# A change to a kernel

A Trainium2 kernel in Tile. Each change is traced through the code before it is run; then its result is given, and at the end why.

## The inputs

From the reference program:

~~~python
D_MODEL = 1024
BATCH = 1
SEQ = 512
DEPTH = 2
N_MEM = 256
BLOCK_Q = 128
MIX_WIDTH = D_MODEL
MEM_WIDTH = D_MODEL // 4
MAIN_WIDTH = MIX_WIDTH - MEM_WIDTH
MEM_HEADS = 4
MEM_DIM = MEM_WIDTH // MEM_HEADS
MLA_V = 64
MLA_HEADS = MAIN_WIDTH // MLA_V
MLA_NOPE = 64
MLA_ROPE = 32
MLA_QK = MLA_NOPE + MLA_ROPE
Q_LORA = 384
KV_LORA = 256
ROPE_THETA = 10000.0
MAX_POS_OFFSET = 4096
FOX_DIM = 64
FOX_HEADS = MAIN_WIDTH // FOX_DIM
EPS = 1e-6
N_A = (DEPTH + 1) // 2
N_B = DEPTH // 2
A_IN = Q_LORA + KV_LORA + MLA_ROPE + MEM_WIDTH + MIX_WIDTH
B_IN = 3 * MAIN_WIDTH + FOX_HEADS + MEM_WIDTH + MIX_WIDTH
DEPTH_2 = 1
CHUNK = 64
SSD_HEADS = 16
SSD_HEAD_DIM = 64
SSD_INNER = SSD_HEADS * SSD_HEAD_DIM
SSD_GROUPS = 2
SSD_STATE = 128
SSD_CONV = 4
SSD_SCAN_CHUNK = CHUNK
CONV_DIM = SSD_INNER + 2 * SSD_GROUPS * SSD_STATE
SB_HEADS = 16
SB_HEAD_DIM = 64
SB_INNER = SB_HEADS * SB_HEAD_DIM
SB_BLOCK = 128
N_BRANCH = 2
IN_COLS = sum(IN_SIZES)
_drawn_inputs = setup_inputs
def setup_inputs(seed=0):
    out = dict(first_inputs(seed))
    for name, value in second_inputs(seed + 1).items():
        if name != "x":
            out[name + "_2"] = value
    return out
def setup_inputs(seed=0):
    import zlib
    import numpy as np
    out = dict(_drawn_inputs(seed))
    spreads = {}
    factors = {'norm_post': 4.422,
     'mem_norm': 7.424,
     'q_norm_a': 6.038,
     'kv_norm_a': 3.917,
     'b_gate_2': 46.847,
     'conv_b_2': 17.932,
     'd_skip_2': 139.691,
     'norm_pre_2': 4.692,
     'dt_bias_2': 2.819,
     'a_log_2': 3.979,
     'ssd_norm_2': 23.935,
     'norm_post_2': 7.132}
    for name, (base, spread) in spreads.items():
        noise = np.random.default_rng([zlib.crc32(name.encode()), seed]).standard_normal(out[name].shape)
        drawn = base * np.exp(spread * noise) if base else spread * noise
        out[name] = __import__('jax').numpy.asarray(drawn.astype(out[name].dtype))
    for name, factor in factors.items():
        out[name] = (out[name] * factor).astype(out[name].dtype)
    return out
~~~

## The kernel

This version passes the check below. Parts that the changes do not touch are left out, as marked.

~~~python
from contextlib import ExitStack
import numpy as np
import concourse.bass as bass
import concourse.tile as tile
from concourse import mybir
from concourse._compat import with_exitstack
F32 = mybir.dt.float32
F32R = mybir.dt.float32r
I32 = mybir.dt.int32
AF = mybir.ActivationFunctionType
ALU = mybir.AluOpType
AX = mybir.AxisListType
S = 512
D = 1024
M = 256
KT = 8
P = 128
EPS = 1e-6
BIG = float(2.0 ** 100)
OFF = {0: 0, 1: 512, 3: 896, 2: 1024}
BANKS = ((0, 512), (512, 512), (1024, 256))
NPK = 1280
SV = {}
# ... lines 24 to 31 left out
NSV = _n
CT = {}
# ... lines 34 to 40 left out
NCT = _n
@with_exitstack
def tile_kernel(ctx: ExitStack, tc: tile.TileContext, I, out, tap=None):
    nc = tc.nc
    V, A, G, T, SY = nc.vector, nc.scalar, nc.gpsimd, nc.tensor, nc.sync
    cp = ctx.enter_context(tc.tile_pool(name="cp", bufs=1))
    wp = ctx.enter_context(tc.tile_pool(name="wp", bufs=3))
    pg = ctx.enter_context(tc.tile_pool(name="pg", bufs=55))
    wk = ctx.enter_context(tc.tile_pool(name="wk", bufs=2))
    sm = ctx.enter_context(tc.tile_pool(name="sm", bufs=4))
    ps = ctx.enter_context(tc.tile_pool(name="ps", bufs=2, space=bass.MemoryType.PSUM))
    uid = [0]
    def nm(s):
        uid[0] += 1
        return f"{s}{uid[0]}"
    def page(dt=F32):
        return pg.tile([P, S], dt, tag="page", name=nm("page"))
    def tmp(dt=F32):
        return wk.tile([P, S], dt, tag="tmp", name=nm("tmp"), bufs=6)
    def bank(tag, bufs):
        return ps.tile([P, 512], F32, tag=tag, name=nm(tag), bufs=bufs)
    def pj():
        return bank("pj", 2)
    def at():
        return bank("at", 5)
    def pvb():
        return bank("pv", 1)
    def small(n=4, dt=F32):
        return sm.tile([P, n], dt, tag=f"small{n}", name=nm("sm"), bufs=12)
    def mm(o, l, r, start, stop, skip=False):
        if skip:
            T.matmul(o, l, r, start=start, stop=stop, skip_group_check=True)
        else:
            T.matmul(o, l, r, start=start, stop=stop)
    def tt(o, a, b, op, eng=None):
        (eng or V).tensor_tensor(o, a, b, op=op)
    def stt(o, a, s, b, op0, op1):
        V.scalar_tensor_tensor(o, a, s, b, op0=op0, op1=op1)
    def hi(o, a, scale=1.0):
        A.activation(o, a, AF.Copy, scale=scale)
    def lo(o, a, h, scale=None, eng=None):
        if scale is None:
            tt(o, a, h.bitcast(F32), ALU.subtract, eng)
        else:
            stt(o, a, scale, h.bitcast(F32), ALU.mult, ALU.subtract)
    ct = cp.tile([P, NCT], F32, name="ct")
    sv = cp.tile([P, NSV], F32, name="sv")
    def svc(name, k=0):
        c = SV[name] + k
        return sv[:, c:c + 1]
    def c_(name, w):
        c = CT[name]
        return ct[:, c:c + w]
    def load_h(src):
        ts_ = [page() for _ in range(KT)]
        for k in range(KT):
            SY.dma_start(ts_[k], src[:, k * S:(k + 1) * S])
        return ts_
    hT = load_h(I["x"])
    SY.dma_start(sv, I["sv"])
    SY.dma_start(ct, I["ct"])
    pos_i = wk.tile([P, S], I32, tag="tmp", name="pos_i", bufs=6)
    SY.dma_start(pos_i, I["pos"])
    memT = [page() for _ in range(4)]
    for k in range(4):
        SY.dma_start(memT[k], I["mem"][:, k * S:(k + 1) * S])
    ident = c_("ident", P)
    cmask = c_("cmask", S)
    ones = cp.tile([P, P], F32, name="ones")
    G.memset(ones, 1.0)
    zeros = cp.tile([P, 64], F32, name="zeros")
    G.memset(zeros, 0.0)
    identR = cp.tile([P, P], F32R, name="identR")
    A.activation(identR, ident, AF.Copy)
    sbmaskR = cp.tile([P, P], F32R, name="sbmaskR")
    A.activation(sbmaskR, c_("sbmask", P), AF.Copy)
    negtriR = cp.tile([P, P], F32R, name="negtriR")
    A.activation(negtriR, c_("negtri", P), AF.Copy)
    negoneR = cp.tile([P, P], F32R, name="negoneR")
    A.activation(negoneR, ones, AF.Copy, scale=-1.0)
    VZ = []
    for i in range(3):
        pair = []
        for w in range(2):
            t = cp.tile([P, 4, 192], F32R, name=f"vz{i}_{w}")
# ... lines 126 to 129 left out
    def vz_next():
        v = VZ[vzi[0] % 3]
        vzi[0] += 1
        return v
    def vz_out(t, j0, nj):
        return t.rearrange("p j (a b) -> p j a b", b=64)[:, j0:j0 + nj, 0:3:2, :]
    wcount = [0]
    def wunit(src, n=1024):
        raw = wp.tile([P, 1024], F32, tag="wr", name=nm("wr"), bufs=3)
        h = wp.tile([P, 1024], F32R, tag="wh", name=nm("wh"), bufs=2)
        l = wp.tile([P, 1024], F32R, tag="wl", name=nm("wl"), bufs=2)
        SY.dma_start(raw[:, :n], src)
        hi(h[:, :n], raw[:, :n])
        wcount[0] += 1
        lo(l[:, :n], raw[:, :n], h[:, :n], eng=G if wcount[0] % 3 else V)
        return h, l
    def fm(po, w, X, nk=KT, base=0, stride=P, m=P, n=S):
        h, l = w
        XH, XL = X
        for k in range(nk):
            mm(po[:m, :n], h[:, base + k * stride: base + k * stride + m], XH[k][:, :n], k == 0, False)
        for k in range(nk):
            mm(po[:m, :n], l[:, base + k * stride: base + k * stride + m], XH[k][:, :n], False, False)
        for k in range(nk):
            mm(po[:m, :n], h[:, base + k * stride: base + k * stride + m], XL[k][:, :n], False, k == nk - 1)
    def proj(src, X, n=S):
        po = pj()
        fm(po, wunit(src), X, n=n)
        return po
    def rnorm(ss, n, ntok):
        nb = ntok // P
        po = pj()
        for j in range(nb):
            mm(po[:, j:j + 1], ss[:, j * P:(j + 1) * P], ones[:, 0:1], True, True)
        v = small(4)[:, :nb]
        V.tensor_scalar(v, po[:, :nb], 1.0 / n, EPS, op0=ALU.mult, op1=ALU.add)
        yi = small(4, I32)[:, :nb]
        V.tensor_scalar(yi, v.bitcast(I32), 1, None, op0=ALU.logical_shift_right)
        y = small(4, I32)[:, :nb]
        V.tensor_scalar(y, yi, -1.0, 1597463007.0, op0=ALU.mult, op1=ALU.add)
        y = y.bitcast(F32)
        for _ in range(3):
            a = small(4)[:, :nb]
            tt(a, y, y, ALU.mult)
            b = small(4)[:, :nb]
            stt(b, a, -0.5, v, ALU.mult, ALU.mult)
            y2 = small(4)[:, :nb]
            stt(y2, b, 1.5, y, ALU.add, ALU.mult)
            y = y2
        return y
    def bcast(r, ntok):
        nb = ntok // P
        d = tmp()
        d3 = d.rearrange("p (j q) -> p j q", q=P)[:, :nb]
        tt(d3, ident.unsqueeze(1).to_broadcast([P, nb, P]), r.unsqueeze(2).to_broadcast([P, nb, P]), ALU.mult)
        po = pj()
        mm(po[:, :ntok], ones, d[:, :ntok], True, True)
        return po
    def sumsq(tiles, ntok=S, src_psum=None):
        ss = None
        for t in tiles:
            q = tmp()
            A.activation(q[:, :ntok], t, AF.Square)
            if ss is None:
                ss = q
            else:
                tt(ss[:, :ntok], ss[:, :ntok], q[:, :ntok], ALU.add)
        return ss
    def normed(tiles, rb, gname, ntok=S):
        XH, XL = [], []
        for k, t in enumerate(tiles):
            f = tmp()[:, :ntok]
            stt(f, t, svc(gname, k), rb[:, :ntok], ALU.mult, ALU.mult)
            h, l = page(F32R), page(F32R)
            hi(h[:, :ntok], f)
            lo(l[:, :ntok], f, h[:, :ntok], eng=G if k % 2 else V)
            XH.append(h)
            XL.append(l)
        return XH, XL
    def q_stack(po, scale=1.0):
        t = wk.tile([P, 2, S], F32R, tag="qs", name=nm("qs"), bufs=2)
        hi(t[0:64, 0], po[0:64], scale)
        hi(t[64:128, 1], po[64:128], scale)
        stt(t[64:128, 0], po[0:64], scale, t[0:64, 0].bitcast(F32), ALU.mult, ALU.subtract)
        stt(t[0:64, 1], po[64:128], scale, t[64:128, 1].bitcast(F32), ALU.mult, ALU.subtract)
        return t
    def k_dup(po, n=S, scale=None):
        hl = wk.tile([P, 2, S], F32R, tag="hl", name=nm("hl"), bufs=1)
        t = wk.tile([P, 2, 2, S], F32R, tag="kd", name=nm("kd"), bufs=2)
        hi(hl[:, 0, :n], po[:, :n], scale or 1.0)
        lo(hl[:, 1, :n], po[:, :n], hl[:, 0, :n], scale=scale)
        for a in range(2):
            for b in range(2):
                SY.dma_start(t[64 * b:64 * b + 64, a, :, :n].bitcast(F32), hl[64 * a:64 * a + 64, :, :n].bitcast(F32))
        return t
    def v_tm(srcs, X, nj, ncol_half=4):
        ws = [wunit(s) for s in srcs]
        XH, XL = X
        slots = [vz_next(), vz_next()]
        for j0 in range(0, nj, 2):
            po = pj()
            for j in (j0, j0 + 1):
                o = po[:, (j - j0) * 256:(j - j0) * 256 + 256]
                tk = slice(j * P, (j + 1) * P)
                for ps_, (x, wi) in enumerate(((XH, 0), (XH, 1), (XL, 0))):
                    for k in range(KT):
                        w = ws[k // 4][wi][:, (k % 4) * 256:(k % 4) * 256 + 256]
                        mm(o, x[k][:, tk], w, ps_ == 0 and k == 0, ps_ == 2 and k == KT - 1)
            p4 = po.rearrange("p (j a b) -> p j a b", j=2, b=64)
            for p2 in range(2):
                zh, zl = slots[p2]
                src = p4[:, :, 2 * p2:2 * p2 + 2, :]
                hi(vz_out(zh, j0, 2), src)
                lo(vz_out(zl, j0, 2), src, vz_out(zh, j0, 2))
        return slots
    def softmax_T(scores, scale, causal):
        mx, nb, l, rl = small(4), small(4), small(4), small(4)
        if causal:
            p3, p02, p1 = page(), page(), page()
            pt = (p02[:, 0:128], p1[:, 0:256], p02[:, 128:512], p3)
        else:
            p01, p23 = page(), page()
            pt = (p01[:, :M], p01[:, M:], p23[:, :M], p23[:, M:])
        sb = None
        for i in (3, 2, 1, 0) if causal else range(4):
            n = (i + 1) * P if causal else M
            if causal:
                if i != 0:
                    sb = at()
                if i == 2:
                    s2 = sb
                sp = (s2[:, 384:512] if i == 0 else sb[:, :n])
            else:
                if i % 2 == 0:
                    sb = at()
                sp = sb[:, (i % 2) * M:(i % 2) * M + M]
            scores(i, sp, n)
            p = pt[i]
            if causal:
                V.tensor_tensor_reduce(p, sp, cmask[:, S - n:], op0=ALU.add, op1=ALU.max,
                                       accum_out=mx[:, i:i + 1], scale=1.0, scalar=-3.0e38)
                src = p
            else:
                V.tensor_reduce(mx[:, i:i + 1], sp, axis=AX.X, op=ALU.max)
                src = sp
            V.tensor_scalar(nb[:, i:i + 1], mx[:, i:i + 1], -scale, None, op0=ALU.mult)
            A.activation(p, src, AF.Exp, bias=nb[:, i:i + 1], scale=scale, accum_out=l[:, i:i + 1])
            V.reciprocal(rl[:, i:i + 1], l[:, i:i + 1])
            V.tensor_scalar(p, p, rl[:, i:i + 1], None, op0=ALU.mult)
        PH, PL = [], []
        if causal:
            groups = (((2,), 2, 256), ((1, 3), 1, 512), ((0,), 0, 512))
        else:
            groups = (((0,), 0, 512), ((1,), 1, 512))
        for js, bi, w in groups:
            tb = at()
            for j in js:
                for i in range(j if causal else 0, 4):
                    c = OFF[j] + (i - j) * P - bi * 512 if causal else i * P
                    T.transpose(tb[:, c:c + P], pt[i][:, j * P:(j + 1) * P], ident)
            h, l2 = page(F32R), page(F32R)
            hi(h[:, :w], tb[:, :w])
            lo(l2[:, :w], tb[:, :w], h[:, :w])
            PH.append(h)
            PL.append(l2)
        if causal:
            PH.reverse()
            PL.reverse()
        return PH, PL
    def pv_acc(pv, vz, a, PH, PL, causal, first, last):
        zh, zl = vz
        js = range(4) if causal else range(2)
        seq = []
        for j in js:
            if causal:
                bi, c, w, q0 = OFF[j] // 512, OFF[j] % 512, S - j * P, j * P
            else:
                bi, c, w, q0 = j, 0, S, 0
            vs = slice(64 * a, 64 * a + P)
            for z, p in ((zh, PH), (zl, PH), (zh, PL)):
                seq.append((pv[:, q0:q0 + w], z[:, j, vs], p[bi][:, c:c + w]))
        for n, (o, l, r) in enumerate(seq):
            mm(o, l, r, first and n == 0, last and n == len(seq) - 1)
    def gated(pv, sg2):
        f = tmp()
        stt(f, pv, 0.5, sg2, ALU.mult, ALU.mult)
        h, l = page(F32R), page(F32R)
        hi(h, f)
        lo(l, f, h, eng=G)
        return h, l
    def silu2(po, o=None):
        t = tmp()
        A.activation(t, po, AF.Tanh, scale=0.5)
        o = o or page()
        stt(o, t, 1.0, po, ALU.add, ALU.mult)
        return o
    pos_f = tmp()
    V.tensor_copy(pos_f, pos_i)
    rope = []
    for w in ("a", "b"):
# ... lines 330 to 332 left out
        V.tensor_scalar(kk, u, 12582912.0, None, op0=ALU.add)
        V.tensor_scalar(kk, kk, 12582912.0, None, op0=ALU.subtract)
# ... lines 335 to 341 left out
        if w == "a":
            G.memset(r[0:64], 1.0)
        else:
            G.memset(r[64:128], 1.0)
        rope.append(r)
    mem_t = [memT[k // 2][:, (k % 2) * M:(k % 2) * M + M] for k in range(KT)]
    ss = sumsq(mem_t, M)
    rb = bcast(rnorm(ss, D, M), M)
    mn = [page(F32R) for _ in range(8)]
    MX = tuple([mn[4 * w + k // 2][:, (k % 2) * M:(k % 2) * M + M] for k in range(KT)] for w in range(2))
    for k in range(KT):
        f = tmp()[:, :M]
        stt(f, mem_t[k], svc("memn", k), rb[:, :M], ALU.mult, ALU.mult)
        hi(MX[0][k], f)
        lo(MX[1][k], f, MX[0][k])
    hsave = [tc.dram_tile([P, KT * S], F32, name=f"hsave{i}") for i in range(2)]
    def residual(X, wsrc, gname, src, dst):
        os, ss = [], None
        hT = load_h(src)
        for n in range(KT):
            po = proj(wsrc[n], X)
            o = page()
            A.activation(o, po, AF.Copy)
            q = tmp()
            A.activation(q, po, AF.Square)
            if ss is None:
                ss = q
            else:
                tt(ss, ss, q, ALU.add)
            os.append(o)
        rb = bcast(rnorm(ss, D, S), S)
        for k in range(KT):
            stt(os[k], os[k], svc(gname, k), rb, ALU.mult, ALU.mult)
            tt(os[k], hT[k], os[k], ALU.add)
            SY.dma_start(dst[:, k * S:(k + 1) * S], os[k])
        return os
    def prenorm(hT, gname):
        ss = sumsq(hT)
        rb = bcast(rnorm(ss, D, S), S)
        return normed(hT, rb, gname)
    def mem_attention(layer, qsrc, X, Y, sg):
        km = []
        for p2 in range(2):
            po = proj(I["wm"][layer * 4 + p2], MX, n=M)
            km.append(k_dup(po, M))
        vm = v_tm([I["wm"][layer * 4 + 2], I["wm"][layer * 4 + 3]], MX, 2)
        for p2 in range(2):
            qs = q_stack(proj(qsrc[p2], X))
            pv = pvb()
            for a in range(2):
                def scores(i, sp, n):
                    mm(sp, qs[:, a, i * P:(i + 1) * P], km[p2][:, a, 0, :M], True, False)
                    mm(sp, qs[:, a, i * P:(i + 1) * P], km[p2][:, a, 1, :M], False, True)
                PH, PL = softmax_T(scores, 0.125, False)
                pv_acc(pv, vm[p2], a, PH, PL, False, a == 0, a == 1)
            Y[6 + p2] = gated(pv, sg[6 + p2])
    X = prenorm(hT, "pre0")
    if tap:
        for k in range(KT):
            tap(f"xa{k}", X[0][k].bitcast(F32))
    cq = []
    for n in range(3):
        o = page()
        A.activation(o, proj(I["wa"][n], X), AF.Copy)
        cq.append(o)
    ckv = []
    for n in range(2):
        o = page()
        A.activation(o, proj(I["wa"][3 + n], X), AF.Copy)
        ckv.append(o)
    po = pj()
    fm(po, wunit(I["wkr"], 512), X, stride=64, m=64)
    kr = tmp()
    tt(kr[0:64], po[0:64], rope[1][0:64], ALU.mult)
    po = pj()
    mm(po, c_("fold", P)[0:64], kr[0:64], True, True)
    krh = [page(F32R), page(F32R)]
    hi(krh[0], po)
    lo(krh[1], po, krh[0])
    def k_slots():
        kt = [wk.tile([P, 2, 2, S], F32R, tag="kd", name=f"ks{i}", bufs=2) for i in range(2)]
        return [kt[i // 2][:, i % 2] for i in range(4)]
    sg = [silu2(proj(I["wa"][7 + n], X)) for n in range(8)]
    Y = [None] * 8
    mem_attention(0, [I["wa"][5], I["wa"][6]], X, Y, sg)
    KS = k_slots()
    for i in range(4):
        r = slice(64, 128) if i % 2 == 0 else slice(0, 64)
        for w in range(2):
            SY.dma_start(KS[i][r, w].bitcast(F32), krh[w][r].bitcast(F32))
    cqn = normed(cq, bcast(rnorm(sumsq(cq), 384, S), S), "qn")
    ckvn = normed(ckv, bcast(rnorm(sumsq(ckv), 256, S), S), "kvn")
    sc_a = float(np.float32(96 ** -0.5))
    for g in range(3):
        wkv = wunit(I["wkvu"][g])
        slots = [vz_next(), vz_next()]
        for j0 in (0, 2):
            po = pj()
            for j in (j0, j0 + 1):
                o = po[:, (j - j0) * 256:(j - j0) * 256 + 256]
                tk = slice(j * P, (j + 1) * P)
# ... lines 443 to 452 left out
        for p2 in range(2):
# ... lines 454 to 463 left out
            for a in range(2):
                po = pj()
                fm(po, wq, cqn, nk=3, base=a * 384)
                f = tmp()
                tt(f, po, rope[a], ALU.mult)
                qs = wk.tile([P, 2, S], F32R, tag="qs", name=nm("qa"), bufs=2)
                hi(qs[:, 0], f)
                lo(qs[:, 1], f, qs[:, 0], eng=G)
                ks = KS[(2 * pr + a) % 4]
                def scores(i, sp, n):
                    q = slice(i * P, (i + 1) * P)
                    mm(sp, qs[:, 0, q], ks[:, 0, :n], True, False)
                    mm(sp, qs[:, 0, q], ks[:, 1, :n], False, False)
                    mm(sp, qs[:, 1, q], ks[:, 0, :n], False, True)
                PH, PL = softmax_T(scores, sc_a, True)
                pv_acc(pv, slots[p2], a, PH, PL, True, a == 0, a == 1)
            Y[pr] = gated(pv, sg[pr])
    hT = residual(([y[0] for y in Y], [y[1] for y in Y]), [I["wo"][n] for n in range(8)], "post0", I["x"], hsave[0])
    if tap:
        for k in range(KT):
            tap(f"ha{k}", hT[k])
    def softplus(z, rows):
        e, u, p_ = tmp()[:rows], tmp()[:rows], tmp()[:rows]
        V.tensor_scalar(e, z, 40.0, None, op0=ALU.min)
        A.activation(e, e, AF.Exp)
        A.activation(u, e, AF.Ln, bias=1.0)
        tt(u, u, z, ALU.max)
        V.tensor_scalar(p_, e, -1.0 / 6, None, op0=ALU.mult)
        for cst in (1.0 / 5, -1.0 / 4, 1.0 / 3, -1.0 / 2, 1.0):
            stt(p_, p_, cst, e, ALU.add, ALU.mult)
        m = wk.tile([P, S], I32, tag="tmp", name=nm("msk"), bufs=6)[:rows]
        V.tensor_scalar(m, e, 0.0625, None, op0=ALU.is_lt)
        V.copy_predicated(u, m, p_)
        return u
    X = prenorm(hT, "pre1")
    po = pj()
    fm(po, wunit(I["wf"], 96), X, stride=12, m=12)
    z = tmp()
    V.tensor_scalar(z[:12], po[:12], svc("bf")[:12], -1.0, op0=ALU.add, op1=ALU.mult)
    sp_ = softplus(z[:12], 12)
    fc = tmp()
    V.tensor_tensor_scan(fc[:12], sp_, sp_, 0.0, ALU.add, ALU.bypass)
    FR, FB = page(F32R), page()
    A.activation(FR, c_("frow", 1).to_broadcast([P, S]), AF.Copy)
    V.tensor_copy(FB, c_("fcol", 1).to_broadcast([P, S]))
    hi(FR[0:12], fc[:12])
    lo(FR[32:44], fc[:12], FR[0:12])
    A.activation(FB[64:76], FR[0:12].bitcast(F32), AF.Copy, scale=-1.0)
    A.activation(FB[96:108], FR[32:44].bitcast(F32), AF.Copy, scale=-1.0)
    sg = [silu2(proj(I["wb"][20 + n], X)) for n in range(8)]
    Y = [None] * 8
    mem_attention(1, [I["wb"][18], I["wb"][19]], X, Y, sg)
    for g in range(3):
        slots = v_tm([I["wb"][12 + 2 * g], I["wb"][13 + 2 * g]], X, 4)
        for p2 in range(2):
            pr = g * 2 + p2
            kd = k_dup(proj(I["wb"][6 + pr], X))
            qs = q_stack(proj(I["wb"][pr], X), 0.125)
            pv = pvb()
            for a in range(2):
                hd = 2 * pr + a
                fl = tmp(F32R)
                V.tensor_scalar(fl, FB, c_("fsel", 12)[:, hd:hd + 1], None, op0=ALU.mult)
                def scores(i, sp, n):
                    q = slice(i * P, (i + 1) * P)
                    mm(sp, qs[:, a, q], kd[:, a, 0, :n], True, False)
                    mm(sp, qs[:, a, q], kd[:, a, 1, :n], False, False)
                    mm(sp, fl[:, q], FR[:, :n], False, True)
                PH, PL = softmax_T(scores, 1.0, True)
                pv_acc(pv, slots[p2], a, PH, PL, True, a == 0, a == 1)
            Y[pr] = gated(pv, sg[pr])
    hT = residual(([y[0] for y in Y], [y[1] for y in Y]), [I["wo"][8 + n] for n in range(8)], "post1", hsave[0], hsave[1])
    if tap:
        for k in range(KT):
            tap(f"hb{k}", hT[k])
    X = prenorm(hT, "pre2")
    WC = I["wc"]
    po = pj()
    fm(po, wunit(I["wdt"], 128), X, stride=16, m=16)
    z = tmp()
    V.tensor_scalar(z[:16], po[:16], svc("dtb")[:16], None, op0=ALU.add)
    dt = softplus(z[:16], 16)
    na = small(1)
    A.activation(na[:16], svc("alog")[:16], AF.Exp)
    da = tmp()
    V.tensor_scalar(da[:16], dt, na[:16], -1.0, op0=ALU.mult, op1=ALU.mult)
    AR = [page() for _ in range(3)]
# ... lines 551 to 553 left out
    AHL = [page(F32R) for _ in range(3)]
    for (base, w), t in zip(BANKS, AHL):
# ... lines 556 to 558 left out
    sel = cp.tile([P, 16], F32R, name="sel")
# ... lines 560 to 564 left out
    nA = cp.tile([P, 4, 16], F32, name="nA")
    A.activation(nA, tb[:, 0:64].rearrange("p (j h) -> p j h", h=16), AF.Copy, scale=-1.0)
    dtT = cp.tile([P, 4, 16], F32, name="dtT")
    V.tensor_copy(dtT, tb[:, 64:128].rearrange("p (j h) -> p j h", h=16))
    cvh = cp.tile([P, 60], F32, name="cvh")
    V.tensor_scalar(cvh, sv[:, SV["convw"]:SV["convw"] + 60], 0.5, None, op0=ALU.mult)
    def conv(n):
        po = proj(WC[8 + n], X)
        acc = tmp()
        A.activation(acc, po, AF.Identity, bias=cvh[:, 48 + n:49 + n], scale=cvh[:, n * 4 + 3:n * 4 + 4])
        for d in (1, 2, 3):
            stt(acc[:, d:], po[:, :S - d], cvh[:, n * 4 + 3 - d:n * 4 + 4 - d], acc[:, d:], ALU.mult, ALU.add)
        t = tmp()
        A.activation(t, acc, AF.Tanh)
        o = page()
        stt(o, t, 1.0, acc, ALU.add, ALU.mult)
        return o
    BC = []
# ... lines 583 to 586 left out
        lo(l, o, h, eng=G)
        BC.append((h, l))
    GM = []
    for g in range(2):
        (bh, bl), (chh, cl) = BC[g], BC[2 + g]
        gm = [page() for _ in range(3)]
        for js, base, w in (((0,), 0, 512), ((1, 3), 512, 512), ((2,), 1024, 256)):
            tb = at()
            for j in js:
# ... lines 596 to 600 left out
                mm(o, bl[:, q], chh[:, j * P:], False, True)
            A.activation(gm[base // 512][:, :w], tb[:, :w], AF.Copy)
        for j in range(4):
            b = gm[OFF[j] // 512][:, OFF[j] % 512:OFF[j] % 512 + P]
            G.affine_select(b, b, pattern=[[1, P]], compare_op=ALU.is_ge, fill=0.0, base=0, channel_multiplier=-1)
        GM.append(gm)
    xs = [conv(n) for n in range(8)]
    sz = [silu2(proj(WC[n], X)) for n in range(8)]
    if tap:
        tap("dt", dt)
        tap("dtT", dtT)
        tap("nA", nA)
        for k in range(KT):
            tap(f"xs{k}", xs[k])
    gy = []
    for g in range(4):
        slots = [vz_next(), vz_next()]
        for j0 in (0, 2):
# ... lines 619 to 632 left out
        for p2 in range(2):
            pr = 2 * g + p2
            pv = pvb()
            for a in range(2):
                hd = 2 * pr + a
                PH, PL = [], []
                for js, bi, w in (((0,), 0, 512), ((1, 3), 1, 512), ((2,), 2, 256)):
# ... lines 640 to 647 left out
                    tt(e, e, GM[hd // 8][bi][:, :w], ALU.mult, G if bi else V)
                    h, l = page(F32R), page(F32R)
                    hi(h[:, :w], e)
                    lo(l[:, :w], e, h[:, :w], eng=V if bi else G)
                    PH.append(h)
                    PL.append(l)
                pv_acc(pv, slots[p2], a, PH, PL, True, a == 0, a == 1)
            y = tmp()
            stt(y, xs[pr], svc("dskip", pr), pv, ALU.mult, ALU.add)
            stt(sz[pr], y, 0.5, sz[pr], ALU.mult, ALU.mult)
    if tap:
        for k in range(KT):
            tap(f"gy{k}", sz[k])
    YH, YL = [], []
    for g in range(2):
        ts_ = sz[4 * g:4 * g + 4]
        rb = bcast(rnorm(sumsq(ts_), 512, S), S)
        for k in range(4):
            f = tmp()
            stt(f, ts_[k], svc("ssdn", 4 * g + k), rb, ALU.mult, ALU.mult)
            h, l = page(F32R), page(F32R)
            hi(h, f)
            lo(l, f, h, eng=G)
            YH.append(h)
            YL.append(l)
    bgh = cp.tile([P, 16], F32, name="bgh")
    V.tensor_scalar(bgh, sv[:, SV["bgate"]:SV["bgate"] + 16], 0.5, None, op0=ALU.mult)
    m1 = []
    for n in range(8):
        t = tmp()
        A.activation(t, proj(WC[52 + n], X), AF.Tanh, bias=bgh[:, n:n + 1], scale=0.5)
        po = proj(I["wp"][n], (YH, YL))
        o = page()
        stt(o, t, 1.0, po, ALU.add, ALU.mult)
        m1.append(o)
    ob = []
    A.preload_act_table_set("natural_log_exp_and_others")
    for g in range(4):
        slots = v_tm([WC[36 + 2 * g], WC[37 + 2 * g]], X, 4)
        for p2 in range(2):
            pr = 2 * g + p2
            qd = k_dup(proj(WC[20 + pr], X), scale=0.125)
            kst = q_stack(proj(WC[28 + pr], X))
            pv = pvb()
            for a in range(2):
                zb, SH, SL = [], [], []
                for js, base, w in (((0,), 0, 512), ((1, 3), 512, 512), ((2,), 1024, 256)):
                    b = at()
                    zb.append(b)
# ... lines 697 to 714 left out
                PH, PL = [None] * 3, [None] * 3
# ... lines 716 to 733 left out
            o = page()
            A.activation(o, pv, AF.Copy)
            ob.append(o)
    if tap:
        for k in range(KT):
            tap(f"ob{k}", ob[k])
    Y = []
    for n in range(8):
        s2 = silu2(proj(WC[44 + n], X), tmp())
        Y.append(gated(ob[n], s2))
    YY = ([y[0] for y in Y], [y[1] for y in Y])
    ZH, ZL = [], []
    for n in range(8):
        t = tmp()
        A.activation(t, proj(WC[60 + n], X), AF.Tanh, bias=bgh[:, 8 + n:9 + n], scale=0.5)
        po = proj(I["wp"][8 + n], YY)
        m2 = tmp()
        stt(m2, t, 1.0, po, ALU.add, ALU.mult)
        tt(m2, m2, m1[n], ALU.add)
        h, l = page(F32R), page(F32R)
        hi(h, m2, 0.5)
        lo(l, m2, h, scale=0.5)
        ZH.append(h)
        ZL.append(l)
    residual((ZH, ZL), [I["wp"][16 + n] for n in range(8)], "post2", hsave[1], out)
def _units(w, cols=P):
    k, n = w.shape
    return np.ascontiguousarray(
        w.reshape(k // P, P, n // cols, cols).transpose(2, 1, 0, 3).reshape(n // cols, P, -1)
    )
def _vunits(w):
    n = w.shape[1]
    return np.ascontiguousarray(
        w.reshape(2, 4, P, n // 256, 256).transpose(3, 0, 2, 1, 4).reshape(2 * (n // 256), P, 1024)
    )
def _cols(v):
    return v.reshape(-1, P).T
def _constants():
# ... lines 772 to 793 left out
    return c
def prepare(x, mem, positions, norm_pre, norm_post, mem_norm, w_mem_kv, w_out, w_in_a, q_norm_a,
            kv_norm_a, w_q_up_a, w_kv_up_a, w_in_b, b_f, norm_pre_2, w_in_2, b_gate_2, conv_w_2,
            conv_b_2, dt_bias_2, a_log_2, d_skip_2, ssd_norm_2, w_ssd_proj_2, w_sb_proj_2, w_out_2,
# ... lines 798 to 802 left out
    sv = np.zeros((P, NSV), np.float32)
    def put(name, v):
        sv[:v.shape[0], SV[name]:SV[name] + v.shape[1]] = v
# ... lines 806 to 824 left out
    wa = w_in_a[0]
    a["wa"] = _units(np.concatenate([wa[:, :640], wa[:, 672:]], 1))
    kr = wa[:, 640:672]
# ... lines 828 to 842 left out
    wb = w_in_b[0]
# ... lines 844 to 852 left out
def kernel(**inputs):
# ... lines 854 to 857 left out
    ins = {
        n: nc.dram_tensor(f"in_{n}_dram", a.shape, mybir.dt.from_np(a.dtype), kind="ExternalInput").ap()
        for n, a in arrays.items()
    }
    out = nc.dram_tensor("out_0_dram", (P, KT * S), F32, kind="ExternalOutput").ap()
# ... lines 863 to 868 left out
~~~

## The check

Each version is built for the chip and then run in the instruction-level simulator with its race detector on. The run must end, and the outputs must be finite and agree with the reference within bounds. A version can fail by a data race, a semaphore race, a deadlock, NaN or inf, wrong values, a read of memory that it has not written, or a refusal by the build. The simulator fills memory that was never written with NaN and refuses most reads of bytes that still belong to an earlier tile. Tile gives a tile its slot at its first write; tiles of one tag take their slots in the order in which the code first writes them, while other ready work may be reordered; a deadlock over slots is found when the kernel is built.

## Change 1, to the kernel above

~~~diff
--- before.py
+++ after.py
@@ -43,6 +43,7 @@
 def tile_kernel(ctx: ExitStack, tc: tile.TileContext, I, out, tap=None):
     nc = tc.nc
     V, A, G, T, SY = nc.vector, nc.scalar, nc.gpsimd, nc.tensor, nc.sync
+    ctx.enter_context(tc.manual_schedule(engines={mybir.EngineType.SP}))
     cp = ctx.enter_context(tc.tile_pool(name="cp", bufs=1))
     wp = ctx.enter_context(tc.tile_pool(name="wp", bufs=3))
     pg = ctx.enter_context(tc.tile_pool(name="pg", bufs=55))
@@ -96,14 +97,11 @@
         for k in range(KT):
             SY.dma_start(ts_[k], src[:, k * S:(k + 1) * S])
         return ts_
+    SY.dma_start(sv, I["sv"])
     hT = load_h(I["x"])
-    SY.dma_start(sv, I["sv"])
     SY.dma_start(ct, I["ct"])
     pos_i = wk.tile([P, S], I32, tag="tmp", name="pos_i", bufs=6)
     SY.dma_start(pos_i, I["pos"])
-    memT = [page() for _ in range(4)]
-    for k in range(4):
-        SY.dma_start(memT[k], I["mem"][:, k * S:(k + 1) * S])
     ident = c_("ident", P)
     cmask = c_("cmask", S)
     ones = cp.tile([P, P], F32, name="ones")
@@ -147,11 +145,10 @@
         h, l = w
         XH, XL = X
         for k in range(nk):
-            mm(po[:m, :n], h[:, base + k * stride: base + k * stride + m], XH[k][:, :n], k == 0, False)
-        for k in range(nk):
-            mm(po[:m, :n], l[:, base + k * stride: base + k * stride + m], XH[k][:, :n], False, False)
-        for k in range(nk):
-            mm(po[:m, :n], h[:, base + k * stride: base + k * stride + m], XL[k][:, :n], False, k == nk - 1)
+            c = base + k * stride
+            mm(po[:m, :n], h[:, c:c + m], XH[k][:, :n], k == 0, False)
+            mm(po[:m, :n], l[:, c:c + m], XH[k][:, :n], False, False)
+            mm(po[:m, :n], h[:, c:c + m], XL[k][:, :n], False, k == nk - 1)
     def proj(src, X, n=S):
         po = pj()
         fm(po, wunit(src), X, n=n)
@@ -185,7 +182,7 @@
         po = pj()
         mm(po[:, :ntok], ones, d[:, :ntok], True, True)
         return po
-    def sumsq(tiles, ntok=S, src_psum=None):
+    def sumsq(tiles, ntok=S, eng=None):
         ss = None
         for t in tiles:
             q = tmp()
@@ -193,8 +190,30 @@
             if ss is None:
                 ss = q
             else:
-                tt(ss[:, :ntok], ss[:, :ntok], q[:, :ntok], ALU.add)
+                tt(ss[:, :ntok], ss[:, :ntok], q[:, :ntok], ALU.add, eng)
         return ss
+    def gained(tiles, gname):
+        XH, XL = [], []
+        for k, t in enumerate(tiles):
+            h, l = page(F32R), page(F32R)
+            hi(h, t, svc(gname, k))
+            lo(l, t, h, scale=svc(gname, k))
+            XH.append(h)
+            XL.append(l)
+        return XH, XL
+    def prenorm(hT, gname):
+        X = gained(hT, gname)
+        r = rnorm(sumsq(hT, eng=G), D, S)
+        rb = page()
+        A.activation(rb, bcast(r, S), AF.Copy)
+        return X, rb, r
+    def scaled(po, rb, n=S, c=None):
+        o = tmp()[:, :n]
+        if c is None:
+            tt(o, po[:, :n], rb[:, :n], ALU.mult)
+        else:
+            stt(o, po[:, :n], c, rb[:, :n], ALU.mult, ALU.mult)
+        return o
     def normed(tiles, rb, gname, ntok=S):
         XH, XL = [], []
         for k, t in enumerate(tiles):
@@ -206,23 +225,23 @@
             XH.append(h)
             XL.append(l)
         return XH, XL
-    def q_stack(po, scale=1.0):
+    def q_stack(x):
         t = wk.tile([P, 2, S], F32R, tag="qs", name=nm("qs"), bufs=2)
-        hi(t[0:64, 0], po[0:64], scale)
-        hi(t[64:128, 1], po[64:128], scale)
-        stt(t[64:128, 0], po[0:64], scale, t[0:64, 0].bitcast(F32), ALU.mult, ALU.subtract)
-        stt(t[0:64, 1], po[64:128], scale, t[64:128, 1].bitcast(F32), ALU.mult, ALU.subtract)
+        hi(t[0:64, 0], x[0:64])
+        hi(t[64:128, 1], x[64:128])
+        lo(t[64:128, 0], x[0:64], t[0:64, 0])
+        lo(t[0:64, 1], x[64:128], t[64:128, 1])
         return t
-    def k_dup(po, n=S, scale=None):
+    def k_dup(x, n=S):
         hl = wk.tile([P, 2, S], F32R, tag="hl", name=nm("hl"), bufs=1)
         t = wk.tile([P, 2, 2, S], F32R, tag="kd", name=nm("kd"), bufs=2)
-        hi(hl[:, 0, :n], po[:, :n], scale or 1.0)
-        lo(hl[:, 1, :n], po[:, :n], hl[:, 0, :n], scale=scale)
+        hi(hl[:, 0, :n], x[:, :n])
+        lo(hl[:, 1, :n], x[:, :n], hl[:, 0, :n], eng=G)
         for a in range(2):
             for b in range(2):
-                SY.dma_start(t[64 * b:64 * b + 64, a, :, :n].bitcast(F32), hl[64 * a:64 * a + 64, :, :n].bitcast(F32))
+                A.dma_start(t[64 * b:64 * b + 64, a, :, :n].bitcast(F32), hl[64 * a:64 * a + 64, :, :n].bitcast(F32))
         return t
-    def v_tm(srcs, X, nj, ncol_half=4):
+    def v_tm(srcs, X, nj, r):
         ws = [wunit(s) for s in srcs]
         XH, XL = X
         slots = [vz_next(), vz_next()]
@@ -238,9 +257,10 @@
             p4 = po.rearrange("p (j a b) -> p j a b", j=2, b=64)
             for p2 in range(2):
                 zh, zl = slots[p2]
-                src = p4[:, :, 2 * p2:2 * p2 + 2, :]
-                hi(vz_out(zh, j0, 2), src)
-                lo(vz_out(zl, j0, 2), src, vz_out(zh, j0, 2))
+                for j in (j0, j0 + 1):
+                    src = p4[:, j - j0, 2 * p2:2 * p2 + 2, :]
+                    hi(vz_out(zh, j, 1)[:, 0], src, r[:, j:j + 1])
+                    lo(vz_out(zl, j, 1)[:, 0], src, vz_out(zh, j, 1)[:, 0], scale=r[:, j:j + 1])
         return slots
     def softmax_T(scores, scale, causal):
         mx, nb, l, rl = small(4), small(4), small(4), small(4)
@@ -310,19 +330,18 @@
                 seq.append((pv[:, q0:q0 + w], z[:, j, vs], p[bi][:, c:c + w]))
         for n, (o, l, r) in enumerate(seq):
             mm(o, l, r, first and n == 0, last and n == len(seq) - 1)
-    def gated(pv, sg2):
-        f = tmp()
-        stt(f, pv, 0.5, sg2, ALU.mult, ALU.mult)
+    def gated(o, x):
+        silu2(x)
+        stt(x, o, 0.5, x, ALU.mult, ALU.mult)
         h, l = page(F32R), page(F32R)
-        hi(h, f)
-        lo(l, f, h, eng=G)
+        hi(h, x)
+        lo(l, x, h, eng=G)
         return h, l
-    def silu2(po, o=None):
+    def silu2(x):
         t = tmp()
-        A.activation(t, po, AF.Tanh, scale=0.5)
-        o = o or page()
-        stt(o, t, 1.0, po, ALU.add, ALU.mult)
-        return o
+        A.activation(t, x, AF.Tanh, scale=0.5)
+        stt(x, t, 1.0, x, ALU.add, ALU.mult)
+        return x
     pos_f = tmp()
     V.tensor_copy(pos_f, pos_i)
     rope = []
@@ -344,16 +363,26 @@
         else:
             G.memset(r[64:128], 1.0)
         rope.append(r)
-    mem_t = [memT[k // 2][:, (k % 2) * M:(k % 2) * M + M] for k in range(KT)]
-    ss = sumsq(mem_t, M)
-    rb = bcast(rnorm(ss, D, M), M)
-    mn = [page(F32R) for _ in range(8)]
-    MX = tuple([mn[4 * w + k // 2][:, (k % 2) * M:(k % 2) * M + M] for k in range(KT)] for w in range(2))
-    for k in range(KT):
-        f = tmp()[:, :M]
-        stt(f, mem_t[k], svc("memn", k), rb[:, :M], ALU.mult, ALU.mult)
-        hi(MX[0][k], f)
-        lo(MX[1][k], f, MX[0][k])
+    mem_ = {}
+    def memory(tiles):
+        mt = [tiles[k // 2][:, (k % 2) * M:(k % 2) * M + M] for k in range(KT)]
+        mh, ml = [page(F32R) for _ in range(4)], [page(F32R) for _ in range(4)]
+        MX = tuple([m[k // 2][:, (k % 2) * M:(k % 2) * M + M] for k in range(KT)] for m in (mh, ml))
+        for k in range(KT):
+            hi(MX[0][k], mt[k], svc("memn", k))
+            lo(MX[1][k], mt[k], MX[0][k], scale=svc("memn", k))
+        if not mem_:
+            r = cp.tile([P, 4], F32, name="rmem")
+            V.tensor_copy(r[:, 0:2], rnorm(sumsq(mt, M, eng=G), D, M))
+            rb = cp.tile([P, M], F32, name="rbmem")
+            A.activation(rb, bcast(r[:, 0:2], M)[:, :M], AF.Copy)
+            mem_["r"], mem_["rb"] = r, rb
+        return MX
+    def load_mem():
+        ts_ = [page() for _ in range(4)]
+        for k in range(4):
+            SY.dma_start(ts_[k], I["mem"][:, k * S:(k + 1) * S])
+        return ts_
     hsave = [tc.dram_tile([P, KT * S], F32, name=f"hsave{i}") for i in range(2)]
     def residual(X, wsrc, gname, src, dst):
         os, ss = [], None
@@ -372,21 +401,24 @@
         rb = bcast(rnorm(ss, D, S), S)
         for k in range(KT):
             stt(os[k], os[k], svc(gname, k), rb, ALU.mult, ALU.mult)
-            tt(os[k], hT[k], os[k], ALU.add)
+            tt(os[k], hT[k], os[k], ALU.add, G if k % 2 else V)
             SY.dma_start(dst[:, k * S:(k + 1) * S], os[k])
         return os
-    def prenorm(hT, gname):
-        ss = sumsq(hT)
-        rb = bcast(rnorm(ss, D, S), S)
-        return normed(hT, rb, gname)
-    def mem_attention(layer, qsrc, X, Y, sg):
+    def mem_kv(layer, MX):
         km = []
         for p2 in range(2):
             po = proj(I["wm"][layer * 4 + p2], MX, n=M)
-            km.append(k_dup(po, M))
-        vm = v_tm([I["wm"][layer * 4 + 2], I["wm"][layer * 4 + 3]], MX, 2)
+            km.append(k_dup(scaled(po, mem_["rb"], M), M))
+        vm = v_tm([I["wm"][layer * 4 + 2], I["wm"][layer * 4 + 3]], MX, 2, mem_["r"])
+        return km, vm
+    def raw(pv):
+        o = page()
+        A.activation(o, pv, AF.Copy)
+        return o
+    def mem_attention(km, vm, qsrc, X, rb):
+        O = []
         for p2 in range(2):
-            qs = q_stack(proj(qsrc[p2], X))
+            qs = q_stack(scaled(proj(qsrc[p2], X), rb))
             pv = pvb()
             for a in range(2):
                 def scores(i, sp, n):
@@ -394,43 +426,45 @@
                     mm(sp, qs[:, a, i * P:(i + 1) * P], km[p2][:, a, 1, :M], False, True)
                 PH, PL = softmax_T(scores, 0.125, False)
                 pv_acc(pv, vm[p2], a, PH, PL, False, a == 0, a == 1)
-            Y[6 + p2] = gated(pv, sg[6 + p2])
-    X = prenorm(hT, "pre0")
-    if tap:
-        for k in range(KT):
-            tap(f"xa{k}", X[0][k].bitcast(F32))
+            O.append(raw(pv))
+        return O
+    def gate(O, srcs, X, rb):
+        YH, YL = [], []
+        for n in range(8):
+            h, l = gated(O[n], scaled(proj(srcs[n], X), rb))
+            YH.append(h)
+            YL.append(l)
+        return YH, YL
+    X, rb, r = prenorm(hT, "pre0")
     cq = []
     for n in range(3):
         o = page()
-        A.activation(o, proj(I["wa"][n], X), AF.Copy)
+        tt(o, proj(I["wa"][n], X), rb, ALU.mult)
         cq.append(o)
     ckv = []
     for n in range(2):
         o = page()
-        A.activation(o, proj(I["wa"][3 + n], X), AF.Copy)
+        tt(o, proj(I["wa"][3 + n], X), rb, ALU.mult)
         ckv.append(o)
     po = pj()
     fm(po, wunit(I["wkr"], 512), X, stride=64, m=64)
     kr = tmp()
     tt(kr[0:64], po[0:64], rope[1][0:64], ALU.mult)
+    tt(kr[0:64], kr[0:64], rb[0:64], ALU.mult)
     po = pj()
     mm(po, c_("fold", P)[0:64], kr[0:64], True, True)
     krh = [page(F32R), page(F32R)]
     hi(krh[0], po)
     lo(krh[1], po, krh[0])
-    def k_slots():
-        kt = [wk.tile([P, 2, 2, S], F32R, tag="kd", name=f"ks{i}", bufs=2) for i in range(2)]
-        return [kt[i // 2][:, i % 2] for i in range(4)]
-    sg = [silu2(proj(I["wa"][7 + n], X)) for n in range(8)]
-    Y = [None] * 8
-    mem_attention(0, [I["wa"][5], I["wa"][6]], X, Y, sg)
-    KS = k_slots()
+    kt = [wk.tile([P, 2, 2, S], F32R, tag="kd", name=f"ks{i}", bufs=2) for i in range(2)]
+    KS = [kt[i // 2][:, i % 2] for i in range(4)]
     for i in range(4):
-        r = slice(64, 128) if i % 2 == 0 else slice(0, 64)
+        rr = slice(64, 128) if i % 2 == 0 else slice(0, 64)
         for w in range(2):
-            SY.dma_start(KS[i][r, w].bitcast(F32), krh[w][r].bitcast(F32))
+            SY.dma_start(KS[i][rr, w].bitcast(F32), krh[w][rr].bitcast(F32))
     cqn = normed(cq, bcast(rnorm(sumsq(cq), 384, S), S), "qn")
     ckvn = normed(ckv, bcast(rnorm(sumsq(ckv), 256, S), S), "kvn")
+    O = []
     sc_a = float(np.float32(96 ** -0.5))
     for g in range(3):
         wkv = wunit(I["wkvu"][g])
@@ -468,7 +502,7 @@
                 tt(f, po, rope[a], ALU.mult)
                 qs = wk.tile([P, 2, S], F32R, tag="qs", name=nm("qa"), bufs=2)
                 hi(qs[:, 0], f)
-                lo(qs[:, 1], f, qs[:, 0], eng=G)
+                lo(qs[:, 1], f, qs[:, 0])
                 ks = KS[(2 * pr + a) % 4]
                 def scores(i, sp, n):
                     q = slice(i * P, (i + 1) * P)
@@ -477,8 +511,12 @@
                     mm(sp, qs[:, 1, q], ks[:, 0, :n], False, True)
                 PH, PL = softmax_T(scores, sc_a, True)
                 pv_acc(pv, slots[p2], a, PH, PL, True, a == 0, a == 1)
-            Y[pr] = gated(pv, sg[pr])
-    hT = residual(([y[0] for y in Y], [y[1] for y in Y]), [I["wo"][n] for n in range(8)], "post0", I["x"], hsave[0])
+            O.append(raw(pv))
+    km, vm = mem_kv(0, memory(load_mem()))
+    O += mem_attention(km, vm, I["wa"][5:7], X, rb)
+    Y = gate(O, I["wa"][7:15], X, rb)
+    km, vm = mem_kv(1, memory(load_mem()))
+    hT = residual(Y, [I["wo"][n] for n in range(8)], "post0", I["x"], hsave[0])
     if tap:
         for k in range(KT):
             tap(f"ha{k}", hT[k])
@@ -495,11 +533,12 @@
         V.tensor_scalar(m, e, 0.0625, None, op0=ALU.is_lt)
         V.copy_predicated(u, m, p_)
         return u
-    X = prenorm(hT, "pre1")
+    X, rb, r = prenorm(hT, "pre1")
     po = pj()
     fm(po, wunit(I["wf"], 96), X, stride=12, m=12)
     z = tmp()
-    V.tensor_scalar(z[:12], po[:12], svc("bf")[:12], -1.0, op0=ALU.add, op1=ALU.mult)
+    tt(z[:12], po[:12], rb[:12], ALU.mult)
+    V.tensor_scalar(z[:12], z[:12], svc("bf")[:12], -1.0, op0=ALU.add, op1=ALU.mult)
     sp_ = softplus(z[:12], 12)
     fc = tmp()
     V.tensor_tensor_scan(fc[:12], sp_, sp_, 0.0, ALU.add, ALU.bypass)
@@ -510,15 +549,13 @@
     lo(FR[32:44], fc[:12], FR[0:12])
     A.activation(FB[64:76], FR[0:12].bitcast(F32), AF.Copy, scale=-1.0)
     A.activation(FB[96:108], FR[32:44].bitcast(F32), AF.Copy, scale=-1.0)
-    sg = [silu2(proj(I["wb"][20 + n], X)) for n in range(8)]
-    Y = [None] * 8
-    mem_attention(1, [I["wb"][18], I["wb"][19]], X, Y, sg)
+    O = []
     for g in range(3):
-        slots = v_tm([I["wb"][12 + 2 * g], I["wb"][13 + 2 * g]], X, 4)
+        slots = v_tm([I["wb"][12 + 2 * g], I["wb"][13 + 2 * g]], X, 4, r)
         for p2 in range(2):
             pr = g * 2 + p2
-            kd = k_dup(proj(I["wb"][6 + pr], X))
-            qs = q_stack(proj(I["wb"][pr], X), 0.125)
+            kd = k_dup(scaled(proj(I["wb"][6 + pr], X), rb))
+            qs = q_stack(scaled(proj(I["wb"][pr], X), rb, c=0.125))
             pv = pvb()
             for a in range(2):
                 hd = 2 * pr + a
@@ -531,17 +568,20 @@
                     mm(sp, fl[:, q], FR[:, :n], False, True)
                 PH, PL = softmax_T(scores, 1.0, True)
                 pv_acc(pv, slots[p2], a, PH, PL, True, a == 0, a == 1)
-            Y[pr] = gated(pv, sg[pr])
-    hT = residual(([y[0] for y in Y], [y[1] for y in Y]), [I["wo"][8 + n] for n in range(8)], "post1", hsave[0], hsave[1])
+            O.append(raw(pv))
+    O += mem_attention(km, vm, I["wb"][18:20], X, rb)
+    Y = gate(O, I["wb"][20:28], X, rb)
+    hT = residual(Y, [I["wo"][8 + n] for n in range(8)], "post1", hsave[0], hsave[1])
     if tap:
         for k in range(KT):
             tap(f"hb{k}", hT[k])
-    X = prenorm(hT, "pre2")
+    X, rb, r = prenorm(hT, "pre2")
     WC = I["wc"]
     po = pj()
     fm(po, wunit(I["wdt"], 128), X, stride=16, m=16)
     z = tmp()
-    V.tensor_scalar(z[:16], po[:16], svc("dtb")[:16], None, op0=ALU.add)
+    tt(z[:16], po[:16], rb[:16], ALU.mult)
+    V.tensor_scalar(z[:16], z[:16], svc("dtb")[:16], None, op0=ALU.add)
     dt = softplus(z[:16], 16)
     na = small(1)
     A.activation(na[:16], svc("alog")[:16], AF.Exp)
@@ -569,7 +609,7 @@
     cvh = cp.tile([P, 60], F32, name="cvh")
     V.tensor_scalar(cvh, sv[:, SV["convw"]:SV["convw"] + 60], 0.5, None, op0=ALU.mult)
     def conv(n):
-        po = proj(WC[8 + n], X)
+        po = scaled(proj(WC[8 + n], X), rb)
         acc = tmp()
         A.activation(acc, po, AF.Identity, bias=cvh[:, 48 + n:49 + n], scale=cvh[:, n * 4 + 3:n * 4 + 4])
         for d in (1, 2, 3):
@@ -605,7 +645,6 @@
             G.affine_select(b, b, pattern=[[1, P]], compare_op=ALU.is_ge, fill=0.0, base=0, channel_multiplier=-1)
         GM.append(gm)
     xs = [conv(n) for n in range(8)]
-    sz = [silu2(proj(WC[n], X)) for n in range(8)]
     if tap:
         tap("dt", dt)
         tap("dtT", dtT)
@@ -652,19 +691,21 @@
                     PH.append(h)
                     PL.append(l)
                 pv_acc(pv, slots[p2], a, PH, PL, True, a == 0, a == 1)
-            y = tmp()
-            stt(y, xs[pr], svc("dskip", pr), pv, ALU.mult, ALU.add)
-            stt(sz[pr], y, 0.5, sz[pr], ALU.mult, ALU.mult)
+            stt(xs[pr], xs[pr], svc("dskip", pr), pv, ALU.mult, ALU.add)
+    for n in range(8):
+        s2 = silu2(scaled(proj(WC[n], X), rb))
+        stt(xs[n], xs[n], 0.5, s2, ALU.mult, ALU.mult)
+    sz = xs
     if tap:
         for k in range(KT):
             tap(f"gy{k}", sz[k])
     YH, YL = [], []
     for g in range(2):
         ts_ = sz[4 * g:4 * g + 4]
-        rb = bcast(rnorm(sumsq(ts_), 512, S), S)
+        rbg = bcast(rnorm(sumsq(ts_), 512, S), S)
         for k in range(4):
             f = tmp()
-            stt(f, ts_[k], svc("ssdn", 4 * g + k), rb, ALU.mult, ALU.mult)
+            stt(f, ts_[k], svc("ssdn", 4 * g + k), rbg, ALU.mult, ALU.mult)
             h, l = page(F32R), page(F32R)
             hi(h, f)
             lo(l, f, h, eng=G)
@@ -672,22 +713,14 @@
             YL.append(l)
     bgh = cp.tile([P, 16], F32, name="bgh")
     V.tensor_scalar(bgh, sv[:, SV["bgate"]:SV["bgate"] + 16], 0.5, None, op0=ALU.mult)
-    m1 = []
-    for n in range(8):
-        t = tmp()
-        A.activation(t, proj(WC[52 + n], X), AF.Tanh, bias=bgh[:, n:n + 1], scale=0.5)
-        po = proj(I["wp"][n], (YH, YL))
-        o = page()
-        stt(o, t, 1.0, po, ALU.add, ALU.mult)
-        m1.append(o)
     ob = []
     A.preload_act_table_set("natural_log_exp_and_others")
     for g in range(4):
-        slots = v_tm([WC[36 + 2 * g], WC[37 + 2 * g]], X, 4)
+        slots = v_tm([WC[36 + 2 * g], WC[37 + 2 * g]], X, 4, r)
         for p2 in range(2):
             pr = 2 * g + p2
-            qd = k_dup(proj(WC[20 + pr], X), scale=0.125)
-            kst = q_stack(proj(WC[28 + pr], X))
+            qd = k_dup(scaled(proj(WC[20 + pr], X), rb, c=0.125))
+            kst = q_stack(scaled(proj(WC[28 + pr], X), rb))
             pv = pvb()
             for a in range(2):
                 zb, SH, SL = [], [], []
@@ -737,19 +770,23 @@
     if tap:
         for k in range(KT):
             tap(f"ob{k}", ob[k])
-    Y = []
+    m1 = []
     for n in range(8):
-        s2 = silu2(proj(WC[44 + n], X), tmp())
-        Y.append(gated(ob[n], s2))
-    YY = ([y[0] for y in Y], [y[1] for y in Y])
+        t = scaled(proj(WC[52 + n], X), rb)
+        A.activation(t, t, AF.Tanh, bias=bgh[:, n:n + 1], scale=0.5)
+        po = proj(I["wp"][n], (YH, YL))
+        o = page()
+        stt(o, t, 1.0, po, ALU.add, ALU.mult)
+        m1.append(o)
+    YY = gate(ob, WC[44:52], X, rb)
     ZH, ZL = [], []
     for n in range(8):
-        t = tmp()
-        A.activation(t, proj(WC[60 + n], X), AF.Tanh, bias=bgh[:, 8 + n:9 + n], scale=0.5)
+        t = scaled(proj(WC[60 + n], X), rb)
+        A.activation(t, t, AF.Tanh, bias=bgh[:, 8 + n:9 + n], scale=0.5)
         po = proj(I["wp"][8 + n], YY)
-        m2 = tmp()
-        stt(m2, t, 1.0, po, ALU.add, ALU.mult)
-        tt(m2, m2, m1[n], ALU.add)
+        stt(t, t, 1.0, po, ALU.add, ALU.mult)
+        tt(m1[n], t, m1[n], ALU.add)
+        m2 = m1[n]
         h, l = page(F32R), page(F32R)
         hi(h, m2, 0.5)
         lo(l, m2, h, scale=0.5)
~~~

### Trace

1. The hunks, in order.
 - `tc.manual_schedule(engines={mybir.EngineType.SP})`: SP work keeps code order.
 - The `sv` load moves before `hT`; the early `memT` pages are gone.
 - `fm` interleaves its three products per k, in the `pj` bank.
 - `sumsq` gains `eng`; new `gained`, `prenorm`, `scaled` (tags page, tmp, small4).
 - `q_stack` and `k_dup` now read an SBUF `x`; the `k_dup` copies move to the Activation queue (tags qs, hl, kd).
 - `v_tm` scales per token by `r[:, j:j+1]`, writing VZ.
 - `gated`/`silu2` work in place on a tmp.
 - `memory`, `load_mem`, `mem_kv`, `raw`, `gate` replace the old memory block; cp gains `rmem` and `rbmem`.
 - Layer 0: memory attention moves after the MLA loop; then `mem_kv(1, ...)` runs before `residual`.
 - Layer 1: `mem_attention` moves after its loop.
 - Layer 2: row scaling by `rb`; gates, `sz` and `m1` are computed late.

2. `fm`. For nk = 8: first matmul k=0 has start true, then l·XH and h·XL accumulate, and stop falls on h·XL at k=7. One start and one stop in one bank, and every matmul has the same output range. The flags stay correct, because the starting matmul is still issued first and the Trainium skill's PSUM page says writes land in issue order.

3. `scaled` and in-place users. `tt(o, po, rb)` has one PSUM input and one SBUF input, as `rb` is a page filled by `A.activation(rb, bcast(r, S), AF.Copy)`. In `k_dup`, `lo(..., eng=G)` reads `x`, `hl`: is either in PSUM? Every call passes `scaled(...)`, a tmp, so GpSimd touches SBUF only. `sumsq(hT, eng=G)` adds two tmps, also SBUF. Residual's `G` add takes two pages. These are legal placements.

4. `v_tm`. For j0=2, j=3: `src = p4[:, 1, 2*p2:2*p2+2, :]` is [128,2,64], and `vz_out(zh, 3, 1)[:, 0]` is [128,2,64] too. Scale `r[:, 3:4]` is one value per partition, and tokens are on partitions there. `rmem` has columns 0:2 written and nj=2 reads j=0,1. Shapes and initialised reads agree.

5. `r` lifetime. `prenorm` returns `r` in a small4 slot, held across the layer-1 loop, while `softmax_T` takes four more per call. With slots from a free pool, 11 of 12 remain; that is enough for four per softmax and for `rnorm`. No block is shown here.

6. `sv` before `gained`: `svc(gname, k)` reads `sv`, loaded by `SY.dma_start(sv, I["sv"])` and tracked as a dependency. It is allocated above, so the moved line names an existing tile.

7. Space. Added are `rbmem` (1 KiB) and `rmem` (16 bytes before padding). NCT, NSV and the home of the rope tiles are in lines left out, so the total cannot be formed.

8. Tag kd, `bufs=2`, layer 0. `kt` takes both slots, as KS. The MLA loop reads `KS[(2 * pr + a) % 4]` up to pr=5. Then `mem_kv(0)` calls `k_dup` twice: the first writes wait for the KS readers, all earlier in code, so both slots free. `mem_attention(km, vm, I["wa"][5:7], X, rb)` reads both. Then `mem_kv(1, ...)` calls `k_dup` twice, waiting on readers that are again earlier. Both slots now hold layer 1's km[0] and km[1].

9. Tag kd, layer 1. What frees those two? Their last readers are in `scores` of `O += mem_attention(km, vm, I["wb"][18:20], X, rb)`, placed after the loop `for g in range(3)`. At g=0, p2=0 the loop runs `kd = k_dup(scaled(proj(I["wb"][6 + pr], X), rb))`, a third kd tile against two slots. Its first write is the `A.dma_start` into `t`, which must wait for a km release. In the old code `mem_attention(1, ...)` allocated and finished its km before the loop, so at most two were ever live.

10. Can reordering run the memory attention first? Its `scores` write `sb = at()`, tag at. The loop's `softmax_T` calls come earlier in code and write their at tiles first. The first loop at tile, i=3 at pr=0, is written by `mm(sp, qs[:, a, q], kd[:, a, 0, :n], True, False)`, which needs the blocked kd. Tiles of one tag get first writes in code order, so memory attention's at tiles cannot overtake it. The same holds for `qs` (bufs=2) and `pv` (bufs=1): the loop's pv at pr=0 comes before memory attention's pv. The cycle is: kd of pr=0 waits for km; km waits for memory-attention matmuls; those wait for at slots that must first serve pr=0; pr=0 waits for kd. No engine choice breaks it.

11. Does another event free km early? A release depends on all accessors, and the reads at `km[p2][:, a, 0, :M]` and `[:, a, 1, :M]` for both p2 are traced. Neither tile has its last reader before the loop, so neither slot becomes free.

12. VZ. `vz_next` is `VZ[vzi[0] % 3]`. From a base b (a multiple of 3 plus some offset), layer 0's MLA takes 6, `mem_kv(0)` 2, `mem_kv(1)` 2: offsets 8, 9, entries 2 and 0 from a zero start. Layer 1's g=0 takes 10, 11: entries 1 and 2. That rewrites entry 2, holding vm[0], before `pv_acc(pv, vm[p2], ...)` reads it. Whatever the start, five consecutive uses of three entries clobber vm. This alone would give finite wrong values, but only in a kernel that finished building.

13. SP in code order: `residual` loads then wunit loads, and stores follow their computed pages. In layer 0 the loads of `load_mem` precede `load_h(src)` as in the code. This adds constraints without removing the cycle of step 10.

14. Weighing. The kd cycle is certain on every schedule and found when slots are assigned at build. The VZ overwrite is also certain but would show only in a run, and so ranks second. The forecast is a deadlock over the two kd slots, with layer 1's early `mem_kv(1, ...)` holding both across a loop that needs one.

Verdict before the run: it deadlocks (chance of passing: 3 in 100).

### Result

The version deadlocked.

~~~text
DeadlockException: Deadlock detected!
Tile kd818_3685 (needed by I-3688, InstDMACopy from kernel.py::242) is waiting for a slot of tag 'kd' of pool 'wk' (bufs=2); all of that tag's slots are held by kd666_2898, kd673_2939.
Tile hl872_3928 (needed by I-3930, InstActivation from kernel.py::81) is waiting for a slot of tag 'hl' of pool 'wk' (bufs=1); all of that tag's slots are held by hl817_3684.
Tile pj930_4265 (needed by I-4272, InstMatmult from kernel.py::75) is waiting for a slot of tag 'pj' of pool 'ps' (bufs=2); all of that tag's slots are held by pj928_4151, pj929_4208.
Tile wh987_4511 (needed by I-4514, InstActivation from kernel.py::81) is waiting for a slot of tag 'wh' of pool 'wp' (bufs=2); all of that tag's slots are held by wh932_4267, wh939_4308.
Tile wr1043_4759 (needed by I-4762, InstDMACopy from kernel.py::139) is waiting for a slot of tag 'wr' of pool 'wp' (bufs=3); all of that tag's slots are held by wr1040_4753, wr986_4510, wr993_4551.
If the tiles on a line above must be live at the same time, raise bufs= for their tag or give some of them another tag.
  line 900, in kernel: with tile.TileContext(nc) as tc:
~~~

## Trying a fix

Steps 9 and 10 found it: kd818_3685 is the loop's first `kd`, and kd666_2898 and kd673_2939 are layer 1's `km`. Calling `mem_kv(1, ...)` just before its `mem_attention` supplies free slots and also ends step 12's `VZ` overwrite, without extra buffers.

~~~diff
--- before.py
+++ after.py
@@ -516,5 +516,4 @@
     O += mem_attention(km, vm, I["wa"][5:7], X, rb)
     Y = gate(O, I["wa"][7:15], X, rb)
-    km, vm = mem_kv(1, memory(load_mem()))
     hT = residual(Y, [I["wo"][n] for n in range(8)], "post0", I["x"], hsave[0])
     if tap:
@@ -570,4 +569,5 @@
                 pv_acc(pv, slots[p2], a, PH, PL, True, a == 0, a == 1)
             O.append(raw(pv))
+    km, vm = mem_kv(1, memory(load_mem()))
     O += mem_attention(km, vm, I["wb"][18:20], X, rb)
     Y = gate(O, I["wb"][20:28], X, rb)
~~~

Both `kd` tiles of pr=4 and pr=5 have only earlier readers, so the moved `k_dup` calls get slots, and `vm` is read before the next `vz_next`. Pages there count about 16 for X, 3 for `rb`, `FR` and `FB`, 6 for `O` and 12 for memory, 37 of 55 before rope or temporaries. The main risk is a second fault in layer 2, where `YH` and `YL` now hold 16 pages across a partly unprinted loop. Chance of passing: 76 in 100.

The patched version passed the check.

The pass confirms that the build, race detector and values hold with `mem_kv(1, ...)` after the loop; it was not run on a chip. It also clears the forecast's risk over `YH` and `YL`. The patch cures the `kd` cycle. It gives up the change's placement of layer 1's memory projections before `residual`. No run tested the `VZ` overwrite alone. `mem_kv(0, ...)` already stands beside its reader, so it needs no mending.

## Why change 1 failed

The check's rule decides it: tiles of one tag are first written in code order, and a tile needs a free slot at that write. Before the change, `mem_attention(1, ...)` both made and read its `km` ahead of the loop. Both `kd` slots were therefore free to be released when the loop's first `k_dup` asked for one.

On a chip. The build stops while the instructions are being ordered, so no program exists and nothing reaches a chip.

The trace in hindsight. Steps 9 and 10 decided it, and the message confirms the tag, its `bufs=2` and two holders.

Step 3 calls every `rb` a page filled by `prenorm`; in `mem_kv` it is the `cp` tile `rbmem`. That tile is also in SBUF, so the step's conclusion holds.

Step 12's finding stands in the code: from `mem_kv(1, ...)` through the loop there are 2 + 6 = 8 uses of three entries, and the loop's first two already overwrite a `vm` entry. No run showed it by itself. The patched version lacks it, since `mem_attention` reads `vm` before the next `vz_next`. The start value of `vzi` is in left-out lines, and step 12 rightly did not depend on it.

The pass of the patched version also agrees with step 5 on small4 slots and settles the space that step 7 could not total.

To carry over. When a change separates the writing of tiles from their last reader, add to the tiles held the most tiles of the same tag that must be live at once between the two, and compare the sum with `bufs`. Here two are held and the loop needs at least one, against two slots. Check also whether any shared tag stops the reader from running earlier, and whether a hand-rotated buffer such as `VZ` is reused in that gap.
